# A change to a kernel

A Trainium2 kernel in Tile. Each change is traced through the code before it is run; then its result is given, and at the end why.

## The inputs

From the reference program:

~~~python
D_MODEL = 1024
BATCH = 1
SEQ = 512
DEPTH = 1
HEAD_DIM = 64
N_DIFF_HEADS = (D_MODEL // 2) // (2 * HEAD_DIM)
N_DIL_HEADS = (D_MODEL // 2) // HEAD_DIM
DIFF_WIDTH = N_DIFF_HEADS * 2 * HEAD_DIM
DIL_WIDTH = N_DIL_HEADS * HEAD_DIM
MIX_WIDTH = DIFF_WIDTH + DIL_WIDTH
D_FF = 256 * ((8 * D_MODEL // 3 + 255) // 256)
DILATED_CONFIGS = ((128, 1), (512, 4), (2048, 16))
NUM_BUCKETS = 32
MAX_DISTANCE = 2048
N_BIAS_COLS = 2 * N_DIFF_HEADS + N_DIL_HEADS
Q_BLOCK = 128
EPS = 1e-6
kernel_name = 'hybrid_diffattn_dilated_macaron'
_drawn_inputs = setup_inputs
def setup_inputs(seed: int = 0) -> dict:
    key = jax.random.key(seed)
    ks = jax.random.split(key, 20)
    f32 = jnp.float32
    nrm = lambda k, shape, scale: jax.random.normal(k, shape, f32) * scale
    gain = lambda k, shape: 1.0 + 0.05 * jax.random.normal(k, shape, f32)
    return {
        'x': jax.random.normal(ks[0], (BATCH, SEQ, D_MODEL), f32),
        'ffn1_norm': gain(ks[1], (DEPTH, D_MODEL)),
        'ffn1_w_gate': nrm(ks[2], (DEPTH, D_MODEL, D_FF), D_MODEL ** -0.5),
        'ffn1_w_up': nrm(ks[3], (DEPTH, D_MODEL, D_FF), D_MODEL ** -0.5),
        'ffn1_w_down': nrm(ks[4], (DEPTH, D_FF, D_MODEL), D_FF ** -0.5),
        'mix_norm': gain(ks[5], (DEPTH, D_MODEL)),
        'w_in': nrm(ks[6], (DEPTH, D_MODEL, 3 * MIX_WIDTH), D_MODEL ** -0.5),
        'lambda_q1': nrm(ks[7], (DEPTH, HEAD_DIM), 0.1),
        'lambda_k1': nrm(ks[8], (DEPTH, HEAD_DIM), 0.1),
        'lambda_q2': nrm(ks[9], (DEPTH, HEAD_DIM), 0.1),
        'lambda_k2': nrm(ks[10], (DEPTH, HEAD_DIM), 0.1),
        'subln_gain': gain(ks[11], (DEPTH, 2 * HEAD_DIM)),
        'w_out': nrm(ks[12], (DEPTH, MIX_WIDTH, D_MODEL), MIX_WIDTH ** -0.5),
        'ffn2_norm': gain(ks[13], (DEPTH, D_MODEL)),
        'ffn2_w_gate': nrm(ks[14], (DEPTH, D_MODEL, D_FF), D_MODEL ** -0.5),
        'ffn2_w_up': nrm(ks[15], (DEPTH, D_MODEL, D_FF), D_MODEL ** -0.5),
        'ffn2_w_down': nrm(ks[16], (DEPTH, D_FF, D_MODEL), D_FF ** -0.5),
        'rel_bias': nrm(ks[17], (NUM_BUCKETS, N_BIAS_COLS), 0.3),
        'final_norm': gain(ks[18], (D_MODEL,)),
    }
def setup_inputs(seed=0):
    import zlib
    import numpy as np
    out = dict(_drawn_inputs(seed))
    spreads = {}
    factors = {'lambda_k1': 25.056,
     'lambda_q2': 27.944,
     'lambda_k2': 42.028,
     'ffn2_norm': 3.125,
     'lambda_q1': 8.0,
     'mix_norm': 3.91}
    for name, (base, spread) in spreads.items():
        noise = np.random.default_rng([zlib.crc32(name.encode()), seed]).standard_normal(out[name].shape)
        drawn = base * np.exp(spread * noise) if base else spread * noise
        out[name] = __import__('jax').numpy.asarray(drawn.astype(out[name].dtype))
    for name, factor in factors.items():
        out[name] = (out[name] * factor).astype(out[name].dtype)
    return out
~~~

## The kernel

This version passes the check below. Parts that the changes do not touch are left out, as marked.

~~~python
import math
from contextlib import ExitStack
import numpy as np
import concourse.bacc as _bacc
import concourse.bass as bass
import concourse.tile as _tile
from concourse import mybir
from concourse._compat import with_exitstack
from concourse.bass_utils import run_bass_kernel_spmd as _run
from concourse.masks import make_identity
F32 = mybir.dt.float32
F32R = mybir.dt.float32r
I32 = mybir.dt.int32
AF = mybir.ActivationFunctionType
ALU = mybir.AluOpType
AX = mybir.AxisListType
P = 128
S = 512
D = 1024
FF = 2816
KD = D // P
JF = FF // P
HD = 64
NQ = S // P
EPS = 1e-6
LAM0 = 0.8 - 0.6 * math.exp(-0.3 * 0)
NB = 32
MAXD = 2048
RL = 640
BIG = 1.0e30
LAM_MAX = 1.0e30
WARM = 7
DIRECT = (0, 7)
N0 = 6
HS = S // 2
F32_MAX = 3.4028234e38
PSUM = bass.MemoryType.PSUM
DRAM = bass.MemoryType.DRAM
OFF = [0, 128, 384, 768]
@with_exitstack
def tile_macaron(ctx: ExitStack, tc, xs, xT, wf, wgu1, wst1, wd1, wqk, wv, wo, wgu2, wst2, wd2,
                 lams, relb, onehot, addc, out):
    nc = tc.nc
    V, A, G, T = nc.vector, nc.scalar, nc.gpsimd, nc.tensor
    ctx.enter_context(tc.manual_schedule(engines={mybir.EngineType.PE}))
    cp = ctx.enter_context(tc.tile_pool(name="cp", bufs=1))
    sl = ctx.enter_context(tc.tile_pool(name="sl", bufs=1))
    wp = ctx.enter_context(tc.tile_pool(name="wp", bufs=3))
    tp = ctx.enter_context(tc.tile_pool(name="tp", bufs=2))
    sp = ctx.enter_context(tc.tile_pool(name="sp", bufs=4))
    pp = ctx.enter_context(tc.tile_pool(name="pp", bufs=4, space=PSUM))
    dp = ctx.enter_context(tc.tile_pool(name="dp", bufs=1, space=DRAM))
    def slot(i, nm, dt=F32):
        return sl.tile([P, S], dt, tag=f"slot{i}", name=nm)
    def mm_bank(nm):
        return pp.tile([P, S], F32, tag="mm", name=nm, bufs=4)
    cp.tile([P, 96], F32, tag="pad", name="pad")
    xh = [cp.tile([P, S], F32R, tag=f"xh{k}", name=f"xh{k}") for k in range(KD)]
    xl = [cp.tile([P, S], F32R, tag=f"xl{k}", name=f"xl{k}") for k in range(KD)]
    sq = cp.tile([P, S], F32, tag="sq", name="sq")
    ones_m = cp.tile([P, P], F32, tag="ones", name="ones_m")
    ident = cp.tile([P, P], F32, tag="ident", name="ident")
    x = [None] + [cp.tile([P, S], F32, tag=f"x{k}", name=f"x{k}")[:] for k in range(1, KD)]
    x0 = sp.tile([P, S + 4 * KD + 1], F32, tag="x0", name="x0", bufs=1)
    sm = x0[:, S:]
    x[0] = x0[:, :S]
    def load_w(src, nm, n=1024):
        raw = wp.tile([P, 1024], F32, tag="raw", name=f"raw_{nm}")
        nc.sync.dma_start(raw[:, :n], src)
        h = wp.tile([P, 1024], F32R, tag="wh", name=f"wh_{nm}")
        l = wp.tile([P, 1024], F32R, tag="wl", name=f"wl_{nm}")
        return raw, h, l
    def split_w(raw, h, l, a, b):
        A.copy(h[:, a:b], raw[:, a:b])
        V.tensor_tensor(l[:, a:b], raw[:, a:b], h[:, a:b].bitcast(F32), op=ALU.subtract)
    def get_w(src, nm, n=1024):
        raw, h, l = load_w(src, nm, n)
        split_w(raw, h, l, 0, n)
        return h, l
    def mm3(po, wh, wl, mh, ml, first, last, on=False):
        T.matmul(po, wh, mh, start=first, stop=False, skip_group_check=on)
        T.matmul(po, wh, ml, start=False, stop=False, skip_group_check=on)
        T.matmul(po, wl, mh, start=False, stop=last, skip_group_check=on)
    def gain(norm, k):
        return sm[:, norm * KD + k:norm * KD + k + 1]
    def split_x(k, norm, h, l, both=False):
        g = gain(norm, k)
        if both:
            A.activation(h[:, :256], x[k][:, :256], AF.Copy, scale=g)
            V.tensor_scalar_mul(h[:, 256:], x[k][:, 256:], g)
        else:
            A.activation(h[:], x[k], AF.Copy, scale=g)
        V.scalar_tensor_tensor(l[:], x[k], g, h[:].bitcast(F32), op0=ALU.mult, op1=ALU.subtract)
    def early_x(nm):
        return ([slot(28 + k, f"eh{nm}{k}", F32R) for k in range(KD)],
                [slot(36 + k, f"el{nm}{k}", F32R) for k in range(KD)])
    def square_x(k):
        if k == 0:
            A.activation(sq[:], x[k], AF.Square)
        else:
            t = tp.tile([P, S], F32, tag="ob", name=f"sqt{k}")
            A.activation(t[:], x[k], AF.Square)
            G.tensor_tensor(sq[:], sq[:], t[:], op=ALU.add)
    def rsqrt_steps(v, n, nm):
        yi = sp.tile([P, n], I32, tag=f"yi{n}", name=f"yi_{nm}")
        t = sp.tile([P, n], F32, tag=f"yt{n}", name=f"yt_{nm}")
        y = yi[:].bitcast(F32)
        def guess():
            V.tensor_single_scalar(yi[:], v.bitcast(I32), 1, op=ALU.logical_shift_right)
            V.tensor_scalar(yi[:], yi[:], -1.0, float(0x5F3759DF), op0=ALU.mult, op1=ALU.add)
        def newton():
            V.scalar_tensor_tensor(t[:], y, -0.5, y, op0=ALU.mult, op1=ALU.mult)
            V.tensor_tensor(t[:], t[:], v, op=ALU.mult)
            V.scalar_tensor_tensor(y, t[:], 1.5, y, op0=ALU.add, op1=ALU.mult)
        return y, [guess, newton, newton, newton]
    def rsqrt_small(v, n, nm):
        y, steps = rsqrt_steps(v, n, nm)
        for f in steps:
            f()
        return y
    def rstd(nm, res):
        def means():
            ps = pp.tile([P, S], F32, tag="s", name=f"st_{nm}", bufs=2)
            for i in range(NQ):
                T.matmul(ps[:, i:i + 1], sq[:, i * P:(i + 1) * P], ones_d[:, 0:1],
                         start=True, stop=True)
            v = sp.tile([P, NQ], F32, tag="nv", name=f"nv_{nm}")
            V.tensor_scalar_add(v[:], ps[:, :NQ], EPS)
            y = rsqrt_small(v[:], NQ, nm)
            col = res["col"] = sp.tile([P, NQ], F32, tag="rcol", name=f"rcol_{nm}")
            V.tensor_copy(col[:], y)
            dg = res["dg"] = tp.tile([P, S], F32, tag="ptb", name=f"dg_{nm}")
            for i in range(NQ):
                V.tensor_scalar_mul(dg[:, i * P:(i + 1) * P], ident[:], col[:, i:i + 1])
        def spread():
            pb = pp.tile([P, S], F32, tag="s", name=f"bc_{nm}", bufs=2)
            T.matmul(pb[:], ones_m[:], res["dg"][:], start=True, stop=True)
            bc = res["bc"] = cp.tile([P, S], F32, tag="rbc", name=f"rbc_{nm}")
            V.tensor_copy(bc[:], pb[:])
        return means, spread
    def ffn(wgu, wst, wd, norm, early, res, nm, hooks, first=None, last_halves=None):
        eh, el = early
        ah, al, due = [None] * JF, [None] * JF, []
        th, tl = [], []
        def activated(j, t):
            h = ah[j] = slot(j, f"ah{nm}{j}", F32R)
            l = al[j] = slot(JF + j, f"al{nm}{j}", F32R)
            A.copy(h[:], t[:])
            V.tensor_tensor(l[:], t[:], h[:].bitcast(F32), op=ALU.subtract)
        def gate(j, pg, pu):
            bc = res["bc"]
            t1 = tp.tile([P, S], F32, tag="ptb", name=f"t1{nm}{j}")
            V.tensor_tensor(t1[:], pg[:], bc[:], op=ALU.mult)
            A.activation(t1[:], t1[:], AF.Silu)
            t2 = tp.tile([P, S], F32, tag="ob", name=f"t2{nm}{j}")
            V.tensor_tensor(t2[:], pu[:], bc[:], op=ALU.mult)
            V.tensor_tensor(t2[:], t2[:], t1[:], op=ALU.mult)
            activated(j, t2)
        def t_tiles():
            tiles = [tp.tile([P, 1280], F32R, tag=f"pr{i % 2}", name=f"tt{nm}{i}")
                     for i in range(4)]
            more = tp.tile([P, 12 * HS], F32R, tag="tx", name=f"tx{nm}", bufs=1)
            places = [t[:, i * HS:(i + 1) * HS] for t in tiles for i in range(5)]
            places += [more[:, i * HS:(i + 1) * HS] for i in range(12)]
            th.extend(places[4 * p:4 * p + 4] for p in range(4))
            tl.extend(places[16 + 4 * p:20 + 4 * p] for p in range(4))
        def normed(p):
            b = []
            for k in (2 * p, 2 * p + 1):
                t = tp.tile([P, S], F32, tag="ob", name=f"nx{nm}{k}")
                V.scalar_tensor_tensor(t[:], x[k], gain(norm, k), res["bc"][:],
                                       op0=ALU.mult, op1=ALU.mult)
                A.copy(xh[k][:], t[:])
                V.tensor_tensor(xl[k][:], t[:], xh[k][:].bitcast(F32), op=ALU.subtract)
                b += [t[:, :HS], t[:, HS:]]
            ta = tp.tile([P, S], F32, tag="ptb", name=f"ta{nm}{p}")
            tb = tp.tile([P, S], F32, tag="ptb", name=f"tb{nm}{p}")
            t1, t2, t3, t4 = ta[:, :HS], ta[:, HS:], tb[:, :HS], tb[:, HS:]
            V.tensor_tensor(t1, b[1], b[0], op=ALU.subtract)
            V.tensor_tensor(t2, b[3], t1, op=ALU.subtract)
            V.tensor_tensor(t3, b[3], b[1], op=ALU.subtract)
            V.tensor_tensor(t4, b[2], t2, op=ALU.subtract)
            for i, t in enumerate((t1, t2, t3, t4)):
                A.copy(th[p][i], t)
                V.tensor_tensor(tl[p][i], t, th[p][i].bitcast(F32), op=ALU.subtract)
        def block(k, half):
            c = slice(half * HS, (half + 1) * HS)
            return xh[k][:, c], xl[k][:, c]
        def pair(j):
            src = [wst[j + i - N0] for i in range(2)]
            (r0, h0, l0), (r1, h1, l1) = [load_w(src[i][0], f"sg{nm}{j + i}") for i in range(2)]
            u0, u1 = slice(0, 512), slice(512, 1024)
            h2, l2, h3, l3 = [wp.tile([P, 1024], F32R, tag=t, name=f"{t}_{i}{nm}{j}")
                              for i in (2, 3) for t in ("wh", "wl")]
            s1 = tp.tile([P, S], F32, tag="ob", name=f"s1{nm}{j}")
            s2 = tp.tile([P, S], F32, tag="ob", name=f"s2{nm}{j}")
            def split(t, h, l):
                A.copy(h, t)
                V.tensor_tensor(l, t, h.bitcast(F32), op=ALU.subtract)
                return h, l
            a11 = split(r0[:, u0], h0[:, u0], l0[:, u0])
            V.tensor_tensor(s1[:], r1[:, u0], r1[:, u1], op=ALU.add)
            V.tensor_tensor(s2[:], s1[:], r0[:, u0], op=ALU.subtract)
            w2 = split(s2[:], h0[:, u1], l0[:, u1])
            w1 = split(s1[:], h1[:, u0], l1[:, u0])
            V.tensor_tensor(r1[:, u0], r0[:, u0], r1[:, u0], op=ALU.subtract)
            w3 = split(r1[:, u0], h1[:, u1], l1[:, u1])
            a12 = split(r0[:, u1], h2[:, u0], l2[:, u0])
            V.tensor_tensor(s2[:], r0[:, u1], s2[:], op=ALU.subtract)
            a22 = split(r1[:, u1], h2[:, u1], l2[:, u1])
            w4 = split(s2[:], h3[:, u0], l3[:, u0])
            pa, pb, pc, pd = [mm_bank(f"p{c}{nm}{j}")[:, :HS] for c in "wxyz"]
            def product(po, w, mv, first, last):
                for p in range(4):
                    o = slice(p * P, (p + 1) * P)
                    mm3(po, w[0][:, o], w[1][:, o], *mv(p), first and p == 0, last and p == 3, not first)
            def b(i, half):
                return lambda p: block(2 * p + i, half)
            def t(i):
                return lambda p: (th[p][i], tl[p][i])
            g0 = tp.tile([P, S], F32, tag="ptb", name=f"g0{nm}{j}")
            g1 = tp.tile([P, S], F32, tag="ptb", name=f"g1{nm}{j}")
            w = sq[:, :HS] if (j // 2) % 2 else sq[:, HS:]
            left, right = slice(0, HS), slice(HS, S)
            product(pa, a11, b(0, 0), True, True)
            A.copy(w, pa)
            product(pb, w2, t(1), True, True)
            V.tensor_tensor(w, pb, w, op=ALU.add)
            product(pc, w1, t(0), True, True)
            product(pd, w3, t(2), True, True)
            V.tensor_tensor(g1[:, right], pd, w, op=ALU.add)
            V.tensor_tensor(g1[:, right], pc, g1[:, right], op=ALU.add)
            product(pa, a12, b(1, 0), False, True)
            A.activation(g0[:, left], pa, AF.Silu)
            product(pd, a22, t(3), False, True)
            V.tensor_tensor(g1[:, left], pd, w, op=ALU.add)
            A.activation(g1[:], g1[:], AF.Silu)
            product(pc, w4, b(1, 1), False, True)
            V.tensor_tensor(g0[:, right], pc, w, op=ALU.add)
            A.activation(g0[:, right], g0[:, right], AF.Silu)
            for i, g in enumerate((g0, g1)):
                wh, wl = get_w(src[i][1], f"su{nm}{j + i}")
                pu = pp.tile([P, S], F32, tag="t", name=f"pu{nm}{j + i}", bufs=2)
                for k in range(KD):
                    o = slice(k * P, (k + 1) * P)
                    mm3(pu[:], wh[:, o], wl[:, o], xh[k][:], xl[k][:], k == 0, k == KD - 1)
                V.tensor_tensor(g[:], pu[:], g[:], op=ALU.mult)
                activated(j + i, g)
        j0 = 0
        if first is not None:
            j0 = 2
            due += first
        for j in range(j0, N0):
            if j == 2 and first is not None:
                pg, pu = [pp.tile([P, S], F32, tag="t", name=f"p{c}{nm}2", bufs=2) for c in "gu"]
            else:
                pg = mm_bank(f"pg{nm}{j}")
                pu = mm_bank(f"pu{nm}{j}")
            for hf in range(2):
                wh, wl = get_w(wgu[j, hf], f"gu{nm}{j}_{hf}")
                for kk in range(4):
                    k = hf * 4 + kk
                    for c, pt in ((0, pg), (1, pu)):
                        o = kk * 256 + c * P
                        mm3(pt[:], wh[:, o:o + P], wl[:, o:o + P], eh[k][:], el[k][:],
                            k == 0, k == KD - 1)
                    if (j, k) in hooks:
                        hooks[j, k]()
                        while due and "bc" in res:
                            gate(*due.pop(0))
                    if j in (3, 4) and k % 4 == 3:
                        if not th:
                            t_tiles()
                        normed((j - 3) * 2 + k // 4)
            due.append((j, pg, pu))
            while due and "bc" in res:
                gate(*due.pop(0))
        for j in range(N0, JF, 2):
            pair(j)
        for m in range(KD):
            if m == 1 and "down" in hooks:
                hooks["down"]()
            if m == KD - 1 and last_halves is not None:
                parts = [get_w(wd[m, :, c0 * P:min(JF, c0 + 8) * P], f"d{nm}{m}_{c0}",
                               min(8, JF - c0) * P) for c0 in range(0, JF, 8)]
                last_halves(parts, ah, al)
                break
            po = mm_bank(f"pd{nm}{m}")
            for c0 in range(0, JF, 8):
                n = min(8, JF - c0)
                wh, wl = get_w(wd[m, :, c0 * P:(c0 + n) * P], f"d{nm}{m}_{c0}", n * P)
                for kk in range(n):
                    k = c0 + kk
                    o = kk * P
                    mm3(po[:], wh[:, o:o + P], wl[:, o:o + P], ah[k][:], al[k][:],
                        k == 0, k == JF - 1)
            V.scalar_tensor_tensor(x[m], po[:], 0.5, x[m], op0=ALU.mult, op1=ALU.add)
            yield m
    G.memset(ones_m[:], 1.0)
    ones_d = sp.tile([P, 1], F32, tag="onesd", name="ones_d", bufs=1)
    G.memset(ones_d[:], 1.0 / D)
    one = sp.tile([P, 1], F32, tag="one", name="one", bufs=1)
    A.copy(one[:], ones_d[:])
    warm = pp.tile([P, S], F32, tag="s", name="warm", bufs=2)
    for i in range(WARM):
        T.matmul(warm[:, :P], ones_m[:], ones_m[:], start=True, stop=True)
    heads = [[mm_bank(f"p{c}a{j}") for c in "gu"] for j in range(2)]
    sqts = {}
    early = early_x("a")
    def add_square(k):
        V.tensor_tensor(sq[:], sq[:], sqts[k][:], op=ALU.add)
    with tc.manual_schedule(engines={mybir.EngineType.DVE, mybir.EngineType.Activation}):
        for t in range(4):
            raw = wp.tile([P, 1024], F32, tag="raw", name=f"raw_f{t}")
            h = wp.tile([P, 1024], F32R, tag="wh", name=f"wh_f{t}")
            l = wp.tile([P, 1024], F32R, tag="wl", name=f"wl_f{t}")
            for kk in range(2):
                k = 2 * t + kk
                if k == 0:
                    nc.sync.dma_start(x0[:], xs)
                else:
                    nc.sync.dma_start(x[k], xT[(k - 1) * P:k * P, :])
                pieces = [(0, 256), (256, 512)] if k == 0 else [(kk * 512, kk * 512 + 512)]
                for c0, c1 in pieces:
                    nc.sync.dma_start(raw[:, c0:c1], wf[t, :, c0:c1])
                split_x(k, 0, early[0][k], early[1][k], k == 0)
                for c0, c1 in pieces:
                    split_w(raw, h, l, c0, c1)
                if k == 0:
                    square_x(0)
                else:
                    sqts[k] = slot(4 + k, f"sqt{k}")
                    A.activation(sqts[k][:], x[k], AF.Square)
                if k > 1:
                    add_square(k - 1)
                for j in range(2):
                    for c in range(2):
                        o = kk * 512 + (2 * j + c) * P
                        mm3(heads[j][c][:], h[:, o:o + P], l[:, o:o + P],
                            early[0][k][:], early[1][k][:], k == 0, k == KD - 1)
        add_square(KD - 1)
    firsts = [(j, *heads[j]) for j in range(2)]
    make_identity(nc, ident)
    dt_ = dp.tile([16, RL], F32, name="bias_rows")
    def bias_rows():
        oh = tp.tile([P, 1280], F32, tag="pr0", name="oh")[:NB, :RL]
        nc.gpsimd.dma_start(oh, onehot)
        rb = sp.tile([NB, 16], F32, tag="rb", name="rb", bufs=1)
        nc.gpsimd.dma_start(rb[:], relb)
        ac = tp.tile([P, 1280], F32, tag="pr1", name="ac")[:16, :RL]
        nc.gpsimd.dma_start(ac, addc)
        bv = tp.tile([P, 1280], F32, tag="pr0", name="bv")[:16, :RL]
        for c0 in (0, 320):
            pb = pp.tile([P, S], F32, tag="s", name=f"pbias{c0}", bufs=2)
            T.matmul(pb[:16, :320], rb[:], oh[:, c0:c0 + 320], start=True, stop=True)
            V.tensor_tensor(bv[:, c0:c0 + 320], ac[:, c0:c0 + 320], pb[:16, :320],
                            op=ALU.subtract)
        nc.gpsimd.dma_start(dt_[:], bv)
    def strip(h, i):
        b = slot(8 + i, f"strip{h}")
        ap = dt_[h:h + 1, :]
        nc.sync.dma_start(b[:], bass.AP(tensor=ap.tensor, offset=ap.offset,
                                        ap=[[1, P], [1, S]]))
        return b
    n1 = {}
    means, spread = rstd("n1", n1)
    for m in ffn(wgu1, wst1, wd1, 0, early, n1, "a",
                 {(2, 0): means, (2, 3): spread, "down": bias_rows}, firsts):
        split_x(m, 1, xh[m], xl[m])
        square_x(m)
    lt = tp.tile([P, S], F32, tag="ob", name="lt")[:, :4 * HD].rearrange("p (a d) -> p a d", a=4)
    nc.gpsimd.dma_start(lt.rearrange("p a d -> p (a d)"), lams.to_broadcast([P, 4 * HD]))
    lp = tp.tile([P, S], F32, tag="ob", name="lp")[:, :2 * HD].rearrange("p (a d) -> p a d", a=2)
    V.tensor_tensor(lp, lt[:, 0:2, :], lt[:, 2:4, :], op=ALU.mult)
    ls = sp.tile([P, 2], F32, tag="lme", name="ls", bufs=1)
    V.reduce_sum(ls[:], lp, axis=AX.X)
    A.activation(ls[:], ls[:], AF.Exp)
    nlam = sp.tile([P, 1], F32, tag="nlam", name="nlam", bufs=1)
    V.tensor_tensor(nlam[:], ls[:, 1:2], ls[:, 0:1], op=ALU.subtract)
    V.tensor_scalar_add(nlam[:], nlam[:], -LAM0)
    keep = sp.tile([P, 1], F32, tag="keep", name="keep", bufs=1)
    V.tensor_tensor(keep[:], nlam[:], nlam[:], op=ALU.subtract)
    V.tensor_scalar(nlam[:], nlam[:], LAM_MAX, -LAM_MAX, op0=ALU.min, op1=ALU.max)
    V.tensor_tensor(nlam[:], nlam[:], keep[:], op=ALU.add)
    kap = sp.tile([P, 1], F32, tag="kap", name="kap", bufs=1)
    V.tensor_scalar_mul(kap[:], nlam[:], -1.0)
    V.tensor_tensor(kap[:], kap[:], nlam[:], op=ALU.max)
    V.tensor_scalar_max(kap[:], kap[:], 1.0)
    V.reciprocal(kap[:], kap[:])
    kap_eps = sp.tile([P, 1], F32, tag="kape", name="kap_eps", bufs=1)
    V.tensor_scalar(kap_eps[:], kap[:], EPS, kap[:], op0=ALU.mult, op1=ALU.mult)
    kap_top = sp.tile([P, 1], F32, tag="kapt", name="kap_top", bufs=1)
    V.tensor_scalar(kap_top[:], kap[:], F32_MAX, kap[:], op0=ALU.mult, op1=ALU.mult)
    sub8 = sp.tile([P, 1], F32, tag="sub8", name="sub8", bufs=1)
# ... lines 395 to 397 left out
    at = {}
    def put(t, rank, f, *a):
        at.setdefault(t, []).append((rank, f, a))
    units, chunks = [], []
    held = {}
    def unit(src, nm):
        units.append((src, nm))
        return len(units) - 1
    loaded, ready, later = {}, {}, []
    def load(n):
        if n < len(units) and n not in loaded:
            loaded[n] = load_w(*units[n])
            ready[n] = loaded[n][1:]
    def high(n, c):
        raw, h, l = loaded[n]
        A.copy(h[:, c:c + 512], raw[:, c:c + 512])
    def low(n, c):
        raw, h, l = loaded[n]
        V.tensor_tensor(l[:, c:c + 512], raw[:, c:c + 512], h[:, c:c + 512].bitcast(F32),
                        op=ALU.subtract)
    def prep(n, now=False):
        if n >= len(units):
            return
        load(n)
        for c in (0, 512):
            if now:
                split_w(*loaded[n], c, c + 512)
            else:
                later.append((lambda c=c: high(n, c), lambda c=c: low(n, c)))
    def ahead(n):
        prep(n + 2)
        load(n + 3)
        return ready[n]
# ... lines 431 to 459 left out
    def qk_chunks(u):
        us = [unit(wqk[u, hf], f"qk{u}{hf}") for hf in range(2)]
        st = {}
        def chunk(k):
            if k == 0:
                st["pq"] = mm_bank(f"pq{u}")
                st["pk"] = mm_bank(f"pk{u}")
            wh, wl = ahead(us[k // 4]) if k % 4 == 0 else ready[us[k // 4]]
            for c, pt in ((0, st["pq"]), (1, st["pk"])):
                o = (k % 4) * 256 + c * P
                mm3(pt[:], wh[:, o:o + P], wl[:, o:o + P], xh[k][:], xl[k][:],
                    k == 0, k == KD - 1)
        def tiles():
            b0 = 31 + (u % 2) * 6
            qk[u] = [slot(b0 + i, f"{n}{u}", F32R)
                     for i, n in enumerate(("q0", "q1", "k0", "k1", "l0", "l1"))]
            return qk[u]
        def scaled():
            tq = st["tq"] = slot(28, f"tq{u}")
            tk = st["tk"] = slot(30, f"tk{u}")
            V.scalar_tensor_tensor(tq[:], st["pq"][:], -(HD ** -0.5), held["bc"][:],
                                   op0=ALU.mult, op1=ALU.mult)
            V.tensor_tensor(tk[:], st["pk"][:], held["bc"][:], op=ALU.mult)
            return tq, tk
        def evac_q():
            q0, q1, k0, k1, l0, l1 = tiles()
            tq, tk = scaled()
            A.copy(k0[lo, :], tk[lo, :])
            A.copy(k1[hi, :], tk[hi, :])
            A.copy(q0[lo, :], tq[lo, :])
            A.copy(q1[hi, :], tq[hi, :])
        def evac_k():
            q0, q1, k0, k1, l0, l1 = qk[u]
            tq, tk = st["tq"], st["tk"]
            def other_half(t, a, b):
                nc.sync.dma_start(t[b, :].bitcast(F32), t[a, :].bitcast(F32))
            other_half(k0, lo, hi)
            other_half(k1, hi, lo)
            for a, b, kx, lx in ((lo, hi, k0, l0), (hi, lo, k1, l1)):
                V.tensor_tensor(lx[a, :], tk[a, :], kx[a, :].bitcast(F32), op=ALU.subtract)
                other_half(lx, a, b)
            for a, b, qx in ((lo, hi, q0), (hi, lo, q1)):
                V.tensor_tensor(qx[b, :], tq[a, :], qx[a, :].bitcast(F32), op=ALU.subtract)
        def evac_now():
            q0, q1, k0, k1, l0, l1 = tiles()
            tq, tk = scaled()
            for a, b, qx, kx, lx in ((lo, hi, q0, k0, l0), (hi, lo, q1, k1, l1)):
                A.copy(qx[a, :], tq[a, :])
                V.tensor_tensor(qx[b, :], tq[a, :], qx[a, :].bitcast(F32), op=ALU.subtract)
                A.copy(kx[a, :], tk[a, :])
                A.copy(kx[b, :], tk[a, :])
                V.tensor_tensor(lx[a, :], tk[a, :], kx[a, :].bitcast(F32), op=ALU.subtract)
                A.copy(lx[b, :], lx[a, :].bitcast(F32))
# ... lines 513 to 520 left out
    def attention(u, s):
        diff = u < 4
        st = {}
        def begin():
            st["b"] = [strip(2 * u + m, (u % 2) * 2 + m) for m in range(2)]
            st["pr"] = [tp.tile([P, 1280], F32, tag=f"pr{m}", name=f"pr{u}{m}") for m in range(2)]
            for n in ("mx", "ls", "rl"):
                st[n] = sp.tile([P, 2, NQ], F32, tag=n, name=f"{n}{u}")
            for n in ("cc", "cs", "ss"):
                st[n] = sp.tile([P, NQ], F32, tag=n, name=f"{n}{u}")
        def score(m, i):
# ... lines 532 to 535 left out
            ps = pp.tile([P, S], F32, tag="s", name=f"sc{u}{m}{i}", bufs=2)
# ... lines 537 to 545 left out
        def combine(i):
            V.reciprocal(st["rl"][:, :, i:i + 1], st["ls"][:, :, i:i + 1])
            if diff:
                c = st["cc"][:, i:i + 1]
                V.scalar_tensor_tensor(c, st["ls"][:, 0, i:i + 1], nlam[:],
                                       st["rl"][:, 1, i:i + 1], op0=ALU.mult, op1=ALU.mult)
                ri = slice(OFF[i], OFF[i] + (i + 1) * P)
                p0, p1 = st["pr"]
                V.scalar_tensor_tensor(p0[:, ri], p1[:, ri], c, p0[:, ri],
                                       op0=ALU.mult, op1=ALU.add)
        def turn(m, i):
            w = (i + 1) * P
            pt = pp.tile([P, S], F32, tag="t", name=f"pt{u}{m}{i}", bufs=2)
            for k in range(i + 1):
                T.transpose(pt[:, k * P:(k + 1) * P],
                            st["pr"][m][:, OFF[i] + k * P:OFF[i] + (k + 1) * P], ident[:])
            ptb = tp.tile([P, S], F32, tag="ptb", name=f"ptb{u}{m}{i}", bufs=2)
            A.copy(ptb[:, :w], pt[:, :w])
            st["ptb", m, i] = ptb
        def values(m, i):
            if "po" not in st:
                st["po"] = mm_bank(f"po{u}")
                st["po3"] = st["po"][:].rearrange("p (i d) -> p i d", i=NQ)
            d0, dn = (0, P) if diff else (m * HD, HD)
            fo = (u % 4) * P
            for k in range(i + 1):
                T.matmul(st["po3"][:, i, d0:d0 + dn], st["ptb", m, i][:, k * P:(k + 1) * P],
                         vt[u // 4, k][:, fo + d0:fo + d0 + dn], start=k == 0, stop=k == i)
        def squares():
            ob_ = tp.tile([P, S], F32, tag="ob", name=f"ob{u}")
            ob = st["ob"] = ob_[:].rearrange("p (i d) -> p i d", i=NQ)
            if diff:
                V.tensor_scalar_mul(st["cs"][:], st["rl"][:, 0, :], kap[:])
                for i in range(NQ):
                    A.activation(ob[:, i, :], st["po3"][:, i, :], AF.Square,
                                 scale=st["cs"][:, i:i + 1], accum_out=st["ss"][:, i:i + 1])
        def mean():
            f = st["f"] = sp.tile([P, NQ, 1], F32, tag="f", name=f"f{u}")
            f2 = st["f2"] = f[:].rearrange("p i o -> p (i o)")
            ss = st["ss"]
            V.scalar_tensor_tensor(f2, ss[:], kap_top[:], st["cs"][:], op0=ALU.is_le, op1=ALU.mult)
            V.tensor_scalar(ss[:], ss[:], 1.0 / P, kap_eps[:], op0=ALU.mult, op1=ALU.add)
            st["y"], st["rs"] = rsqrt_steps(ss[:], NQ, f"a{u}")
        def scale(a=0, b=NQ):
            po3, ob = st["po3"][:, a:b], st["ob"][:, a:b]
            if diff:
                V.tensor_tensor(st["f2"], st["f2"], st["y"], op=ALU.mult)
                V.tensor_tensor(ob, po3, st["f"][:, a:b].to_broadcast([P, b - a, P]), op=ALU.mult)
            else:
                for m in range(2):
                    r = st["rl"][:, m, a:b].rearrange("p (i o) -> p i o", o=1)
                    V.tensor_tensor(ob[:, :, m * HD:(m + 1) * HD],
                                    po3[:, :, m * HD:(m + 1) * HD],
                                    r.to_broadcast([P, b - a, HD]), op=ALU.mult)
        def finish():
            ot = pp.tile([P, S], F32, tag="t", name=f"ot{u}", bufs=2)
            for i in range(NQ):
                T.transpose(ot[:, i * P:(i + 1) * P], st["ob"][:, i, :], ident[:])
            h = mh[u] = slot(12 + 2 * u, f"mh{u}", F32R)
            l = ml[u] = slot(13 + 2 * u, f"ml{u}", F32R)
            if diff:
                A.activation(h[:], ot[:], AF.Copy, scale=sub8[:])
            else:
                A.copy(h[:], ot[:])
            st["ot"] = ot
        def finish_low():
            h, l, ot = mh[u], ml[u], st["ot"]
            if diff:
                V.scalar_tensor_tensor(l[:], ot[:], sub8[:], h[:].bitcast(F32),
                                       op0=ALU.mult, op1=ALU.subtract)
            else:
                V.tensor_tensor(l[:], ot[:], h[:].bitcast(F32), op=ALU.subtract)
# ... lines 618 to 650 left out
    WO = 3
    wo_units = [unit(wo[m], f"wo{m}") for m in range(KD)]
    wo_ps = {}
    def wo_mm(m, ks):
        wh, wl = ready[wo_units[m]]
        for k in ks:
            o = k * P
            mm3(wo_ps[m][:], wh[:, o:o + P], wl[:, o:o + P], mh[k][:], ml[k][:],
                k == 0, k == KD - 1)
    def wo_chunk(m, c):
        if c == 0:
            if m + 2 < WO:
                prep(wo_units[m] + 2)
            wo_ps[m] = mm_bank(f"pwo{m}")
        wo_mm(m, range(2 * c, 2 * c + 2))
# ... lines 666 to 668 left out
    means, spread = rstd("n2", held)
# ... lines 670 to 698 left out
    def wo_end(m):
        V.tensor_tensor(x[m], wo_ps[m][:], x[m], op=ALU.add)
        split_x(m, 2, early[0][m], early[1][m])
        square_x(m)
    early = early_x("b")
# ... lines 704 to 715 left out
    eps = sp.tile([P, 1], F32, tag="eps", name="eps", bufs=1)
    G.memset(eps[:], EPS)
    def last_halves(parts, ah, al):
        st = {}
        def products(hh, ks):
            if ks[0] == 0:
                st["po", hh] = mm_bank(f"pdl{hh}")
            c = slice(hh * HS, (hh + 1) * HS)
            for k in ks:
                wh, wl = parts[k // 8]
                o = (k % 8) * P
                mm3(st["po", hh][:, :HS], wh[:, o:o + P], wl[:, o:o + P], ah[k][:, c], al[k][:, c],
                    k == 0, k == JF - 1)
        def update(hh):
            c = slice(hh * HS, (hh + 1) * HS)
            V.scalar_tensor_tensor(x[m7][:, c], st["po", hh][:, :HS], 0.5, x[m7][:, c],
                                   op0=ALU.mult, op1=ALU.add)
            t = st["sq", hh] = tp.tile([P, S], F32, tag="ob", name=f"sql{hh}")
            A.activation(t[:, :HS], x[m7][:, c], AF.Square)
        def means(hh):
            ps = pp.tile([P, S], F32, tag="s", name=f"st_n4{hh}", bufs=2)
            n = NQ // 2
            for i in range(n):
                c = slice((hh * n + i) * P, (hh * n + i + 1) * P)
                T.matmul(ps[:, i:i + 1], sq[:, c], ones_d[:, 0:1], start=True, stop=False)
                T.matmul(ps[:, i:i + 1], st["sq", hh][:, i * P:(i + 1) * P], ones_d[:, 0:1],
                         start=False, stop=True)
            y = sp.tile([P, n], F32, tag="ly", name=f"ly{hh}")
            t = sp.tile([P, n], F32, tag="lt", name=f"lt{hh}")
# ... lines 745 to 749 left out
            dg = st["dg", hh] = tp.tile([P, S], F32, tag="ptb", name=f"dgl{hh}")
            for i in range(n):
                V.tensor_scalar_mul(dg[:, i * P:(i + 1) * P], ident[:], y[:, i:i + 1])
        def spread(hh):
            pb = pp.tile([P, S], F32, tag="t", name=f"bcl{hh}", bufs=2)
            T.matmul(pb[:, :HS], ones_m[:], st["dg", hh][:, :HS], start=True, stop=True)
            c = slice(hh * HS, (hh + 1) * HS)
            for g2 in range(KD // 2):
                y = cp.tile([P, S], F32, tag=f"xh{hh * 4 + g2}", name=f"y{hh}{g2}")
                y2 = y[:].rearrange("p (m q) -> p m q", m=2)
                for j in range(2):
                    m = 2 * g2 + j
                    V.scalar_tensor_tensor(y2[:, j, :], x[m][:, c], sm[:, 3 * KD + m:3 * KD + m + 1],
                                           pb[:, :HS], op0=ALU.mult, op1=ALU.mult)
                    if hh == 1 and g2 == KD // 2 - 1:
                        nc.sync.dma_start(out[m * P:(m + 1) * P, c], y2[:, j, :])
                if hh == 0 or g2 < KD // 2 - 1:
                    nc.sync.dma_start(
                        out[2 * g2 * P:(2 * g2 + 2) * P, c].rearrange("(m p) q -> p m q", p=P), y2)
        root = sp.tile([P, 1], F32, tag="root", name="root", bufs=1)
        A.activation(root[:], sq[:, :1], AF.Sqrt)
        products(0, range(JF))
        update(0)
        products(1, range(0, 5))
        means(0)
        products(1, range(5, 11))
        spread(0)
        products(1, range(11, JF))
        update(1)
        means(1)
        spread(1)
    n3 = {}
    means, spread = rstd("n3", n3)
    for m in ffn(wgu2, wst2, wd2, 2, early, n3, "b", {(0, 4): means, (0, 7): spread},
                 last_halves=last_halves):
        square_x(m)
_INS = ["xs", "xT", "wf", "wgu1", "wst1", "wd1", "wqk", "wv", "wo", "wgu2", "wst2", "wd2",
        "lams", "relb", "onehot", "addc"]
_OUT_SHAPE = [D, S]
def _bucket(n):
    n = np.maximum(n, 0)
    ex = NB // 2
    nf = np.maximum(n, 1).astype(np.float32)
    large = ex + (np.log(nf / np.float32(ex)) / np.float32(math.log(MAXD / ex))
                  * np.float32(NB - ex)).astype(np.int32)
    large = np.minimum(large, NB - 1)
    return np.where(n < ex, n, large)
def _shape_constants():
    d = np.arange(RL) - (P - 1)
    b = _bucket(d)
    ok = (d >= 0) & (d < S)
    onehot = ((np.arange(NB)[:, None] == b[None, :]) & ok[None, :]).astype(np.float32)
    mult = ((d <= 128) * 1 + (d % 4 == 0) * 1 + (d % 16 == 0) * 1) * ok
    addc = np.zeros((16, RL), np.float32)
    addc[:8] = np.where(ok, 0.0, BIG)
    addc[8:] = np.where(mult > 0, -np.log(np.maximum(mult, 1)), BIG)
    return onehot, addc
def kernel(x, ffn1_norm, ffn1_w_gate, ffn1_w_up, ffn1_w_down, mix_norm, w_in,
           lambda_q1, lambda_k1, lambda_q2, lambda_k2, subln_gain, w_out,
           ffn2_norm, ffn2_w_gate, ffn2_w_up, ffn2_w_down, rel_bias, final_norm):
    a = np.asarray
    def pair_tiles(l, r):
        n = l.shape[1] // P
        t = np.stack([a(l).reshape(2, 4, P, n, P), a(r).reshape(2, 4, P, n, P)], axis=0)
        return np.ascontiguousarray(t.transpose(4, 1, 3, 2, 0, 5)).reshape(n, 2, P, 1024)
    def col_tiles(w):
        k = w.shape[0] // P
        n = w.shape[1] // P
        return np.ascontiguousarray(a(w).reshape(k, P, n, P).transpose(2, 1, 0, 3)).reshape(n, P, k * P)
    def block_tiles(g, u):
        g, u = [col_tiles(t)[N0:].reshape(JF - N0, P, KD, P) for t in (g, u)]
        g = np.concatenate([g[:, :, 0::2], g[:, :, 1::2]], axis=2)
        return np.ascontiguousarray(np.stack([g, u], axis=1)).reshape(JF - N0, 2, P, KD * P)
    wi = a(w_in[0])
    qa, ka, va, qb, kb, vb = [wi[:, i * 512:(i + 1) * 512] for i in range(6)]
    wqk = pair_tiles(np.concatenate([qa, qb], 1), np.concatenate([ka, kb], 1))
    wv = np.ascontiguousarray(np.stack([va, vb]).reshape(2, 2, 4, P, 2, 256)
                              .transpose(0, 4, 1, 3, 2, 5)).reshape(4, 2, P, 1024)
    gcol = lambda g: a(g).reshape(KD, P).T
    smalls = np.concatenate([gcol(ffn1_norm), gcol(mix_norm), gcol(ffn2_norm), gcol(final_norm),
                             a(subln_gain).reshape(P, 1)], axis=1)
    lams = np.concatenate([a(lambda_q1), a(lambda_q2), a(lambda_k1), a(lambda_k2)], axis=1)
    xT = a(x[0]).T
    onehot, addc = _shape_constants()
    wgu1 = pair_tiles(a(ffn1_w_gate[0]), a(ffn1_w_up[0]))
    wf = wgu1[:2].reshape(2, 2, P, 2, 2, 256).transpose(1, 3, 2, 4, 0, 5).reshape(4, P, 1024)
    arrays = {
        "xs": np.ascontiguousarray(np.concatenate([xT[:P], smalls], axis=1)),
        "xT": np.ascontiguousarray(xT[P:]),
        "wf": np.ascontiguousarray(wf),
        "wgu1": np.ascontiguousarray(wgu1[:N0]),
        "wst1": block_tiles(ffn1_w_gate[0], ffn1_w_up[0]),
        "wd1": col_tiles(a(ffn1_w_down[0])),
        "wqk": wqk,
        "wv": wv,
        "wo": col_tiles(a(w_out[0])),
        "wgu2": np.ascontiguousarray(pair_tiles(a(ffn2_w_gate[0]), a(ffn2_w_up[0]))[:N0]),
        "wst2": block_tiles(ffn2_w_gate[0], ffn2_w_up[0]),
        "wd2": col_tiles(a(ffn2_w_down[0])),
        "lams": np.ascontiguousarray(lams),
        "relb": a(rel_bias),
        "onehot": onehot,
        "addc": addc,
    }
    nc = _bacc.Bacc("TRN2", target_bir_lowering=False, num_devices=1,
                    dynamic_dma_scratch_size=4096)
    args = [nc.dram_tensor(n + "_dram", arrays[n].shape, mybir.dt.from_np(arrays[n].dtype),
                           kind="ExternalInput").ap() for n in _INS]
    args.append(nc.dram_tensor("out_0_dram", _OUT_SHAPE, F32, kind="ExternalOutput").ap())
    with _tile.TileContext(nc) as tc:
        tile_macaron(tc, *args)
    r = _run(nc, [{n + "_dram": arrays[n] for n in _INS}], core_ids=[0])
    return np.ascontiguousarray(r.results[0]["out_0_dram"].T).reshape(1, S, D)
~~~

## The check

Each version is built for the chip and then run in the instruction-level simulator with its race detector on. The run must end, and the outputs must be finite and agree with the reference within bounds. A version can fail by a data race, a semaphore race, a deadlock, NaN or inf, wrong values, a read of memory that it has not written, or a refusal by the build. The simulator fills memory that was never written with NaN and refuses most reads of bytes that still belong to an earlier tile. Tile gives a tile its slot at its first write; tiles of one tag take their slots in the order in which the code first writes them, while other ready work may be reordered; a deadlock over slots is found when the kernel is built.

## Change 1, to the kernel above

~~~diff
--- before.py
+++ after.py
@@ -31,7 +31,8 @@
 LAM_MAX = 1.0e30
 WARM = 7
 DIRECT = (0, 7)
-N0 = 6
+EARLY = (5, 2)
+PAIRED = (6, 4)
 HS = S // 2
 F32_MAX = 3.4028234e38
 PSUM = bass.MemoryType.PSUM
@@ -138,56 +139,70 @@
             bc = res["bc"] = cp.tile([P, S], F32, tag="rbc", name=f"rbc_{nm}")
             V.tensor_copy(bc[:], pb[:])
         return means, spread
-    def ffn(wgu, wst, wd, norm, early, res, nm, hooks, first=None, last_halves=None):
+    def ffn(wgu, wst, wd, n0, n1, norm, early, res, nm, hooks, first=None, last_halves=None):
         eh, el = early
         ah, al, due = [None] * JF, [None] * JF, []
-        th, tl = [], []
+        nx, th, tl = [], [], []
         def activated(j, t):
             h = ah[j] = slot(j, f"ah{nm}{j}", F32R)
             l = al[j] = slot(JF + j, f"al{nm}{j}", F32R)
             A.copy(h[:], t[:])
             V.tensor_tensor(l[:], t[:], h[:].bitcast(F32), op=ALU.subtract)
         def gate(j, pg, pu):
-            bc = res["bc"]
             t1 = tp.tile([P, S], F32, tag="ptb", name=f"t1{nm}{j}")
-            V.tensor_tensor(t1[:], pg[:], bc[:], op=ALU.mult)
-            A.activation(t1[:], t1[:], AF.Silu)
-            t2 = tp.tile([P, S], F32, tag="ob", name=f"t2{nm}{j}")
-            V.tensor_tensor(t2[:], pu[:], bc[:], op=ALU.mult)
-            V.tensor_tensor(t2[:], t2[:], t1[:], op=ALU.mult)
-            activated(j, t2)
-        def t_tiles():
-            tiles = [tp.tile([P, 1280], F32R, tag=f"pr{i % 2}", name=f"tt{nm}{i}")
-                     for i in range(4)]
+            if j < n0:
+                bc = res["bc"]
+                V.tensor_tensor(t1[:], pg[:], bc[:], op=ALU.mult)
+                A.activation(t1[:], t1[:], AF.Silu)
+                t2 = tp.tile([P, S], F32, tag="ob", name=f"t2{nm}{j}")
+                V.tensor_tensor(t2[:], pu[:], bc[:], op=ALU.mult)
+                V.tensor_tensor(t1[:], t2[:], t1[:], op=ALU.mult)
+            else:
+                A.activation(t1[:], pg[:], AF.Silu)
+                V.tensor_tensor(t1[:], pu[:], t1[:], op=ALU.mult)
+            activated(j, t1)
+        def normed_x(p):
+            for k in (2 * p, 2 * p + 1):
+                n = slot(8 + k, f"nx{nm}{k}")
+                nx.append(n)
+                V.scalar_tensor_tensor(n[:], x[k], gain(norm, k), res["bc"][:],
+                                       op0=ALU.mult, op1=ALU.mult)
+                A.copy(xh[k][:], n[:])
+                V.tensor_tensor(xl[k][:], n[:], xh[k][:].bitcast(F32), op=ALU.subtract)
+        def t_places():
+            tp.tile([P, 8], F32, tag="odd", name=f"odd{nm}", bufs=1)
+            rows = [tp.tile([P, 5 * HS], F32R, tag=f"pr{p % 2}", name=f"tt{nm}{p}")
+                    for p in range(4)]
             more = tp.tile([P, 12 * HS], F32R, tag="tx", name=f"tx{nm}", bufs=1)
-            places = [t[:, i * HS:(i + 1) * HS] for t in tiles for i in range(5)]
-            places += [more[:, i * HS:(i + 1) * HS] for i in range(12)]
-            th.extend(places[4 * p:4 * p + 4] for p in range(4))
-            tl.extend(places[16 + 4 * p:20 + 4 * p] for p in range(4))
-        def normed(p):
-            b = []
-            for k in (2 * p, 2 * p + 1):
-                t = tp.tile([P, S], F32, tag="ob", name=f"nx{nm}{k}")
-                V.scalar_tensor_tensor(t[:], x[k], gain(norm, k), res["bc"][:],
-                                       op0=ALU.mult, op1=ALU.mult)
-                A.copy(xh[k][:], t[:])
-                V.tensor_tensor(xl[k][:], t[:], xh[k][:].bitcast(F32), op=ALU.subtract)
-                b += [t[:, :HS], t[:, HS:]]
-            ta = tp.tile([P, S], F32, tag="ptb", name=f"ta{nm}{p}")
-            tb = tp.tile([P, S], F32, tag="ptb", name=f"tb{nm}{p}")
-            t1, t2, t3, t4 = ta[:, :HS], ta[:, HS:], tb[:, :HS], tb[:, HS:]
-            V.tensor_tensor(t1, b[1], b[0], op=ALU.subtract)
-            V.tensor_tensor(t2, b[3], t1, op=ALU.subtract)
-            V.tensor_tensor(t3, b[3], b[1], op=ALU.subtract)
-            V.tensor_tensor(t4, b[2], t2, op=ALU.subtract)
-            for i, t in enumerate((t1, t2, t3, t4)):
-                A.copy(th[p][i], t)
-                V.tensor_tensor(tl[p][i], t, th[p][i].bitcast(F32), op=ALU.subtract)
+            tl.extend(t[:, :4 * HS] for t in rows)
+            th.extend(more[:, 4 * p * HS:4 * (p + 1) * HS] for p in range(3))
+            th.append([t[:, 4 * HS:] for t in rows])
+        def normed_t(p):
+            if p == 0:
+                t_places()
+            t0, t1 = nx[2 * p], nx[2 * p + 1]
+            u0, u1 = slice(0, HS), slice(HS, S)
+            V.tensor_tensor(t0[:, u0], t0[:, u1], t0[:, u0], op=ALU.subtract)
+            V.tensor_tensor(t0[:, u1], t1[:, u1], t0[:, u1], op=ALU.subtract)
+            V.tensor_tensor(t1[:, u1], t1[:, u1], t0[:, u0], op=ALU.subtract)
+            V.tensor_tensor(t1[:, u0], t1[:, u0], t1[:, u1], op=ALU.subtract)
+            for i, t in enumerate((t0, t1)):
+                c = slice(i * S, (i + 1) * S)
+                if p < 3:
+                    A.copy(th[p][:, c], t[:])
+                    V.tensor_tensor(tl[p][:, c], t[:], th[p][:, c].bitcast(F32), op=ALU.subtract)
+                else:
+                    for q, u in enumerate((u0, u1)):
+                        h = th[p][2 * i + q]
+                        A.copy(h, t[:, u])
+                        V.tensor_tensor(tl[p][:, i * S + q * HS:i * S + (q + 1) * HS], t[:, u],
+                                        h.bitcast(F32), op=ALU.subtract)
         def block(k, half):
             c = slice(half * HS, (half + 1) * HS)
             return xh[k][:, c], xl[k][:, c]
         def pair(j):
-            src = [wst[j + i - N0] for i in range(2)]
+            src = [wst[j + i - n1] for i in range(2)]
+            ups = [up(j + i, src[i][1]) for i in range(2)] if j == n1 else []
             (r0, h0, l0), (r1, h1, l1) = [load_w(src[i][0], f"sg{nm}{j + i}") for i in range(2)]
             u0, u1 = slice(0, 512), slice(512, 1024)
             h2, l2, h3, l3 = [wp.tile([P, 1024], F32R, tag=t, name=f"{t}_{i}{nm}{j}")
@@ -217,40 +232,49 @@
             def b(i, half):
                 return lambda p: block(2 * p + i, half)
             def t(i):
-                return lambda p: (th[p][i], tl[p][i])
+                c = slice(i * HS, (i + 1) * HS)
+                return lambda p: (th[p][i] if p == 3 else th[p][:, c], tl[p][:, c])
             g0 = tp.tile([P, S], F32, tag="ptb", name=f"g0{nm}{j}")
             g1 = tp.tile([P, S], F32, tag="ptb", name=f"g1{nm}{j}")
             w = sq[:, :HS] if (j // 2) % 2 else sq[:, HS:]
             left, right = slice(0, HS), slice(HS, S)
             product(pa, a11, b(0, 0), True, True)
             A.copy(w, pa)
-            product(pb, w2, t(1), True, True)
+            product(pb, w2, t(3), True, True)
             V.tensor_tensor(w, pb, w, op=ALU.add)
             product(pc, w1, t(0), True, True)
-            product(pd, w3, t(2), True, True)
+            product(pd, w3, t(1), True, True)
             V.tensor_tensor(g1[:, right], pd, w, op=ALU.add)
             V.tensor_tensor(g1[:, right], pc, g1[:, right], op=ALU.add)
             product(pa, a12, b(1, 0), False, True)
             A.activation(g0[:, left], pa, AF.Silu)
-            product(pd, a22, t(3), False, True)
+            product(pd, a22, t(2), False, True)
             V.tensor_tensor(g1[:, left], pd, w, op=ALU.add)
             A.activation(g1[:], g1[:], AF.Silu)
             product(pc, w4, b(1, 1), False, True)
             V.tensor_tensor(g0[:, right], pc, w, op=ALU.add)
             A.activation(g0[:, right], g0[:, right], AF.Silu)
             for i, g in enumerate((g0, g1)):
-                wh, wl = get_w(src[i][1], f"su{nm}{j + i}")
-                pu = pp.tile([P, S], F32, tag="t", name=f"pu{nm}{j + i}", bufs=2)
-                for k in range(KD):
-                    o = slice(k * P, (k + 1) * P)
-                    mm3(pu[:], wh[:, o], wl[:, o], xh[k][:], xl[k][:], k == 0, k == KD - 1)
+                pu = ups[i] if ups else up(j + i, src[i][1])
                 V.tensor_tensor(g[:], pu[:], g[:], op=ALU.mult)
                 activated(j + i, g)
+        def up(j, src):
+            wh, wl = get_w(src, f"su{nm}{j}")
+            pu = pp.tile([P, S], F32, tag="t", name=f"pu{nm}{j}", bufs=2)
+            for k in range(KD):
+                o = slice(k * P, (k + 1) * P)
+                mm3(pu[:], wh[:, o], wl[:, o], xh[k][:], xl[k][:], k == 0, k == KD - 1)
+            return pu
         j0 = 0
         if first is not None:
             j0 = 2
             due += first
-        for j in range(j0, N0):
+        at_x = [(j, k) for j in range(max(n0 - 2, 1), n0) for k in range(1, KD, 2)]
+        at_t = [(j, k) for j in range(n0, n1) for k in range(1, KD, 2)]
+        prepare = {at_x[p * len(at_x) // 4]: (0, p) for p in range(4)}
+        prepare.update({at_t[p * len(at_t) // 4]: (1, p) for p in range(4)})
+        for j in range(j0, n1):
+            mv = (eh, el) if j < n0 else (xh, xl)
             if j == 2 and first is not None:
                 pg, pu = [pp.tile([P, S], F32, tag="t", name=f"p{c}{nm}2", bufs=2) for c in "gu"]
             else:
@@ -262,20 +286,19 @@
                     k = hf * 4 + kk
                     for c, pt in ((0, pg), (1, pu)):
                         o = kk * 256 + c * P
-                        mm3(pt[:], wh[:, o:o + P], wl[:, o:o + P], eh[k][:], el[k][:],
+                        mm3(pt[:], wh[:, o:o + P], wl[:, o:o + P], mv[0][k][:], mv[1][k][:],
                             k == 0, k == KD - 1)
                     if (j, k) in hooks:
                         hooks[j, k]()
                         while due and "bc" in res:
                             gate(*due.pop(0))
-                    if j in (3, 4) and k % 4 == 3:
-                        if not th:
-                            t_tiles()
-                        normed((j - 3) * 2 + k // 4)
+                    if (j, k) in prepare:
+                        f, p = prepare[j, k]
+                        (normed_x, normed_t)[f](p)
             due.append((j, pg, pu))
             while due and "bc" in res:
                 gate(*due.pop(0))
-        for j in range(N0, JF, 2):
+        for j in range(n1, JF, 2):
             pair(j)
         for m in range(KD):
             if m == 1 and "down" in hooks:
@@ -364,7 +387,7 @@
         return b
     n1 = {}
     means, spread = rstd("n1", n1)
-    for m in ffn(wgu1, wst1, wd1, 0, early, n1, "a",
+    for m in ffn(wgu1, wst1, wd1, EARLY[0], PAIRED[0], 0, early, n1, "a",
                  {(2, 0): means, (2, 3): spread, "down": bias_rows}, firsts):
         split_x(m, 1, xh[m], xl[m])
         square_x(m)
@@ -780,8 +803,8 @@
         spread(1)
     n3 = {}
     means, spread = rstd("n3", n3)
-    for m in ffn(wgu2, wst2, wd2, 2, early, n3, "b", {(0, 4): means, (0, 7): spread},
-                 last_halves=last_halves):
+    for m in ffn(wgu2, wst2, wd2, EARLY[1], PAIRED[1], 2, early, n3, "b",
+                 {(0, 4): means, (0, 7): spread}, last_halves=last_halves):
         square_x(m)
 _INS = ["xs", "xT", "wf", "wgu1", "wst1", "wd1", "wqk", "wv", "wo", "wgu2", "wst2", "wd2",
         "lams", "relb", "onehot", "addc"]
@@ -816,10 +839,10 @@
         k = w.shape[0] // P
         n = w.shape[1] // P
         return np.ascontiguousarray(a(w).reshape(k, P, n, P).transpose(2, 1, 0, 3)).reshape(n, P, k * P)
-    def block_tiles(g, u):
-        g, u = [col_tiles(t)[N0:].reshape(JF - N0, P, KD, P) for t in (g, u)]
+    def block_tiles(g, u, n):
+        g, u = [col_tiles(t)[n:].reshape(JF - n, P, KD, P) for t in (g, u)]
         g = np.concatenate([g[:, :, 0::2], g[:, :, 1::2]], axis=2)
-        return np.ascontiguousarray(np.stack([g, u], axis=1)).reshape(JF - N0, 2, P, KD * P)
+        return np.ascontiguousarray(np.stack([g, u], axis=1)).reshape(JF - n, 2, P, KD * P)
     wi = a(w_in[0])
     qa, ka, va, qb, kb, vb = [wi[:, i * 512:(i + 1) * 512] for i in range(6)]
     wqk = pair_tiles(np.concatenate([qa, qb], 1), np.concatenate([ka, kb], 1))
@@ -837,14 +860,14 @@
         "xs": np.ascontiguousarray(np.concatenate([xT[:P], smalls], axis=1)),
         "xT": np.ascontiguousarray(xT[P:]),
         "wf": np.ascontiguousarray(wf),
-        "wgu1": np.ascontiguousarray(wgu1[:N0]),
-        "wst1": block_tiles(ffn1_w_gate[0], ffn1_w_up[0]),
+        "wgu1": np.ascontiguousarray(wgu1[:PAIRED[0]]),
+        "wst1": block_tiles(ffn1_w_gate[0], ffn1_w_up[0], PAIRED[0]),
         "wd1": col_tiles(a(ffn1_w_down[0])),
         "wqk": wqk,
         "wv": wv,
         "wo": col_tiles(a(w_out[0])),
-        "wgu2": np.ascontiguousarray(pair_tiles(a(ffn2_w_gate[0]), a(ffn2_w_up[0]))[:N0]),
-        "wst2": block_tiles(ffn2_w_gate[0], ffn2_w_up[0]),
+        "wgu2": np.ascontiguousarray(pair_tiles(a(ffn2_w_gate[0]), a(ffn2_w_up[0]))[:PAIRED[1]]),
+        "wst2": block_tiles(ffn2_w_gate[0], ffn2_w_up[0], PAIRED[1]),
         "wd2": col_tiles(a(ffn2_w_down[0])),
         "lams": np.ascontiguousarray(lams),
         "relb": a(rel_bias),
~~~

### Trace

1. The diff in order.
- Constants: `N0 = 6` becomes `EARLY = (5, 2)`, `PAIRED = (6, 4)`.
- `ffn` gains `n0, n1` and a list `nx`.
- `gate`: the product goes to `t1` (tag `ptb`) instead of `t2` (`ob`), with a branch without `bc` for `j >= n0`.
- `normed` splits into `normed_x` (slots 8..15, `xh`, `xl`) and `normed_t` (in place on `nx`; tags `pr0`, `pr1`, `tx`, new `odd`).
- `pair`: `wst` index, up products of the first pair hoisted, `t(i)` renumbered.
- `up`: factored out, PSUM tag `t`.
- Main loop: operand `mv`, table `prepare`, limit `n1`.
- Both calls, `block_tiles`, and the host slices of `wgu` and `wst`.

2. Names and shapes. The parameter `n1` shadows the outer dict `n1` only inside `ffn`; the dict arrives as `res`. `up` is defined after `pair` but before `pair(j)` is called. FFN a loads `wgu1[:6]` and reads j = 2..5; `wst1` has 16 entries, and pairs j = 6, 8, ..., 20 read indices 0..15. FFN b loads 4 and reads j = 0..3; `wst2` has 18, and pairs 4..20 read 0..17. No index leaves its array, and no `N0` remains in the printed lines.

3. The schedule by hand.
- FFN a: `at_x` covers j = 3, 4, eight entries, steps of two: `normed_x` at (3,1), (3,5), (4,1), (4,5). `at_t` covers j = 5: `normed_t` at (5,1), (5,3), (5,5), (5,7).
- FFN b: `range(max(0, 1), 2)` gives j = 1: (1,1), (1,3), (1,5), (1,7). `at_t` has j = 2, 3: (2,1), (2,5), (3,1), (3,5).

Is `res["bc"]` set in time? In a, `spread` runs at (2,3); in b at (0,7). Both precede the first `normed_x`.

4. Who writes `xh` before `mv = (xh, xl)` reads it? In a, j = 5 is the first reader, and `normed_x(3)` at (4,5) has written k = 6, 7. In b, j = 2 reads after (1,7). All writers precede the readers in code, so Tile sees the dependence. FFN b overwrites `xh` after the projection matmuls, which precede it in code; Tile carries that write-after-read. Inside `ffn`, `x[k]` changes only in the down stage.

5. Algebra of the in-place T blocks, with `t0` = [B11 | B12], `t1` = [B21 | B22].
- `t0[:, u0]` = B12 − B11, the old t1.
- `t0[:, u1]` = B22 − B12, the old t3.
- `t1[:, u1]` = B22 − `t0[:, u0]`, the old t2.
- `t1[:, u0]` = B21 − `t1[:, u1]`, the old t4.

The second line still needs the original B12: line one wrote only the left half. The third needs the original B22, not yet overwritten. The layout is index 0 = t1, 1 = t3, 2 = t4, 3 = t2. Uses: `w2` with `t(3)`, `w1` with `t(0)`, `w3` with `t(1)`, `a22` with `t(2)`; each meets its old partner.

6. Placement of T. `more` has 12·256 columns; `th[p]` for p = 0..2 takes 1024 each, ending at 3072. Each row tile has 1280: `tl[p]` takes 0..1023, and `th[3][q]` takes 1024..1279 of row q. For p = 3, i = 1, q = 1: high part `th[3][3]`, low columns 768..1023; `t(3)` reads `th[3][3]` and `tl[3][:, 768:1024]`. For p = 0 both come from one `c`. Every column read is written, and F32R destinations are filled by `A.copy` or a vector subtract. First writes are `tt0` then `tt2` in `pr0`, `tt1` then `tt3` in `pr1`, two buffers each. Attention's `pr` tiles precede FFN b; `bias_rows` runs at down m = 1, after all pairs. The tags have room.

7. Do slots 8..15 for `nx` collide? In a, `sqts[4..7]` used slots 8..11 and are consumed by `add_square` before any gate. `ah[8]` is written in the second pair, after `normed_t`. In b, slots 8..11 held strips and 12..15 held `mh`, `ml` of u = 0, 1, whose last readers are the `wo` matmuls; those feed `x` before `early`, so they complete earlier. `early` uses slots 28..43; `al[6]` takes slot 28 in a pair, after `eh` is last read at j = 4 (a) or j = 1 (b). No later writer must precede an earlier release.

8. Can the hoisted `up` calls deadlock? PE keeps code order: up 0, up 1, then products. Tag `wh` with 3 buffers: su0, su1, h0, then h1 waits for su0, h2 for su1, h3 for h0. h0 is last read by `pb`'s product; h3 is first read by the last product `pc`, after it. `raw` goes su0, su1, r0, r1; r1 waits only on su0's split. The two `pu` tiles fill tag `t`, and nothing else asks for `t` until the second pair, after `V.tensor_tensor(g[:], pu[:], g[:], ...)`. In a, j = 2's `t` banks are freed by its gate earlier. Tag `mm`: `pa`..`pd` wait for the gates of the last two j, which depend on no pair product. No cycle appears.

9. Tags `ptb` and `ob` in `gate`. t1 now lives until `activated`, t2 until the multiply. `dg` takes one `ptb` and is released by `spread`, which precedes the gates in PE order. Then g1 and g0 follow the last t1s. Both release without needing a later tile.

10. PSUM accumulation. `up` uses `start` at k = 0 in its own bank. The pair groups keep their order: `pc` and `pd` reopen with `first=False` after the same product as before. The Trainium skill's PSUM page says a matmul without `first_mm` adds where the bit is set; `pd` takes `w3` then `a22`, and no other `first_mm` falls in that bank between. VectorE operands: `pu` is the only PSUM input in the new gate branch, so the limit of one PSUM input holds.

11. Space: `odd` is never written, and adds at most 32 bytes. Sum: cp 52608, sl 44·2048 = 90112, wp 36864, tp 40960 + 32, giving 220576; `x0` padded 2208; other printed sp tags about 2080 when padded to 32 bytes. That is 224864 of about 225,100 (229376 − 4096, less small reserves), leaving about 250. Left-out lines could add tags, so the exact margin cannot be formed, yet the growth is only 32 bytes on a version that builds. The unwritten `pad` tile is a similar case, though `odd` is requested twice; neither has an accessor to wait on.

12. `sq`: pair j = 4 in b takes the right half as `w`; `means` at (0,4) was its last reader. `square_x(0)` rewrites it after the pairs. Ordered.

13. Weighing. No failing line was found. The riskiest new accesses are the renumbered T blocks overwritten in place, closed by `product(pb, w2, t(3), True, True)` with its three companions matching the layout. Residual risk is the thin SBUF margin and scheduling. The forecast is a pass.

Verdict before the run: it passes the check (chance of passing: 84 in 100).

### Result

The version passed the check.

## Why change 1 passed

A near version deadlocked:

~~~text
DeadlockException: Deadlock detected!
Tile oh_2433 (needed by I-2434, InstDMACopy from kernel.py::366) is waiting for a slot of tag 'pr0' of pool 'tp' (bufs=2); all of that tag's slots are held by tta0_472, tta2_558.
Tile ac_2437 (needed by I-2438, InstDMACopy from kernel.py::370) is waiting for a slot of tag 'pr1' of pool 'tp' (bufs=2); all of that tag's slots are held by tta1_509, tta3_595.
Tile wh_3a6_730 (needed by I-750, InstTensorCopy from kernel.py::207) is waiting for a slot of tag 'wh' of pool 'wp' (bufs=3); all of that tag's slots are held by wh_2a6_728, wh_sga6_722, wh_sga7_726.
[cut]
~~~

From that version to this one (the hunks that bear on the fault; 2 others are left out):

~~~diff
--- before.py
+++ after.py
@@ -198,4 +203,5 @@
         def pair(j):
             src = [wst[j + i - n1] for i in range(2)]
+            ups = [up(j + i, src[i][1]) for i in range(2)] if j == n1 else []
             (r0, h0, l0), (r1, h1, l1) = [load_w(src[i][0], f"sg{nm}{j + i}") for i in range(2)]
             u0, u1 = slice(0, 512), slice(512, 1024)
@@ -227,12 +233,10 @@
                 return lambda p: block(2 * p + i, half)
             def t(i):
-                return lambda p: (th[p][i], tl[p][i])
+                c = slice(i * HS, (i + 1) * HS)
+                return lambda p: (th[p][i] if p == 3 else th[p][:, c], tl[p][:, c])
             g0 = tp.tile([P, S], F32, tag="ptb", name=f"g0{nm}{j}")
             g1 = tp.tile([P, S], F32, tag="ptb", name=f"g1{nm}{j}")
             w = sq[:, :HS] if (j // 2) % 2 else sq[:, HS:]
             left, right = slice(0, HS), slice(HS, S)
-            ups = []
-            if j == n1:
-                ups = [up(j + i, src[i][1]) for i in range(2)]
             product(pa, a11, b(0, 0), True, True)
             A.copy(w, pa)
~~~

The hoisted `up` calls are the fragile place. PE runs in written order, and tag `wh` has three slots taken in the order of first writes.

In the near version, `ups = [up(j + i, src[i][1]) for i in range(2)]` came after the code that splits the four weight pairs, yet before `product(pa, a11, ...)`. So `wh_sga6`, `wh_sga7` and `wh_2a6` took all three slots, and `wh_3a6` stood before the up weights in the tag's order. PE's next matmuls needed those up weights, while the products that would release the three holders stood behind them. The message prints this: `wh_3a6_730` waits, with exactly those three as holders. The waits of `oh` and `ac` on `pr0` and `pr1` are likely consequences: the `tta` tiles are read by products that never run.

Here the `ups` line stands before `load_w`, so su0 and su1 take slots before h0. Their readers come first on PE; h1 then takes su0's slot, h2 su1's, and h3 waits for h0, last read by `product(pb, w2, t(3), True, True)`, before `w4`'s product reads h3.

The rule comes from the check's text (slot at first write, tag order) and from the code's manual PE schedule.

On a chip. No chip run of this version is shown, and a pass in the simulator leaves that open.

The trace in hindsight. Step 8 decided it: it listed su0, su1, h0, h1, h2, h3 against three buffers and showed that h0 is released by `pb`'s product before `pc`'s last product reads h3. That is the cycle which the near version closed.

Step 13 names "the renumbered T blocks overwritten in place" as the riskiest access; the near run points to the order of the `up` calls instead. The algebra of step 5 recounts correctly.

Step 11's bytes recount to 224864 of about 225,100, with about 250 left; the pass settles that the build found space. Step 7's claim about the `wo` matmuls, "so they complete earlier", rests partly on left-out lines; the printed order that serves is that `nx` needs `bc`, built from all of `sq`.

Step 9's "in PE order" is loose: `gate` issues nothing on PE, and the first gates follow `spread` because they read the `bc` it writes.

To carry over. When matmuls are moved ahead on a manually ordered PE, list the first writes of their weight tag against its buffer count, and check that the earlier-written tiles held until a matmul standing behind the moved ones leave slots enough for the moved ones' weights.
